# A change to a kernel

A Trainium2 kernel in Tile for eight cores. Each change is traced through the code before it is run; then its result is given, and at the end why.

## The inputs

From the reference program:

~~~python
D_MODEL = 1024
BATCH = 1
SEQ = 256
DEPTH = 2
D_MIX = D_MODEL
CONV_DIM = D_MIX // 4
CONV_K = 3
MLA_HEADS = 8
MLA_NOPE = 64
MLA_ROPE = 32
MLA_V = 64
MLA_Q_RANK = 384
MLA_KV_RANK = 256
LRU_DIM = D_MIX // 4
LRU_BLOCKS = 4
LRU_BW = LRU_DIM // LRU_BLOCKS
LRU_CONV_K = 4
LRU_C = 8.0
ROPE_THETA = 10000.0
Q_BLOCK = 128
D_FF = 3584
N_EXPERTS = 8
TOP_K = 2
N_DENSE = (DEPTH + 1) // 2
N_MOE = DEPTH // 2
DN_ALPHA = (2.0 * DEPTH) ** 0.25
DN_BETA = (8.0 * DEPTH) ** -0.25
LN_EPS = 1e-5
RMS_EPS = 1e-6
IN_SPLITS = (CONV_DIM, CONV_DIM, CONV_DIM, MLA_Q_RANK, MLA_KV_RANK, MLA_ROPE, LRU_DIM, LRU_DIM)
D_IN = sum(IN_SPLITS)
MIX_SPLITS = (CONV_DIM, MLA_HEADS * MLA_V, LRU_DIM)
kernel_name = "hymba_style_conv_mla_rglru_moe_encoder"
~~~

The reference program's inputs, by name, type and shape, before any split over the cores:

~~~text
x: bfloat16 [1, 256, 1024]
ln_in_g: bfloat16 [1024]
ln_in_b: bfloat16 [1024]
w_in: bfloat16 [2, 1024, 1952]
conv_w: bfloat16 [2, 3, 256]
q_norm_g: bfloat16 [2, 384]
w_uq: bfloat16 [2, 384, 768]
kv_norm_g: bfloat16 [2, 256]
w_ukv: bfloat16 [2, 256, 1024]
lru_conv_w: bfloat16 [2, 4, 256]
lru_conv_b: bfloat16 [2, 256]
lru_wa: bfloat16 [2, 2, 4, 64, 64]
lru_ba: bfloat16 [2, 2, 256]
lru_wi: bfloat16 [2, 2, 4, 64, 64]
lru_bi: bfloat16 [2, 2, 256]
lru_lam: bfloat16 [2, 2, 256]
mix_norm_g: bfloat16 [2, 1024]
w_out: bfloat16 [2, 1024, 1024]
ln1_g: bfloat16 [2, 1024]
ln1_b: bfloat16 [2, 1024]
dense_w_gate: bfloat16 [1, 1024, 3584]
dense_w_up: bfloat16 [1, 1024, 3584]
dense_w_down: bfloat16 [1, 3584, 1024]
moe_w_router: bfloat16 [1, 1024, 8]
moe_w_gate: bfloat16 [1, 8, 1024, 3584]
moe_w_up: bfloat16 [1, 8, 1024, 3584]
moe_w_down: bfloat16 [1, 8, 3584, 1024]
ln2_g: bfloat16 [2, 1024]
ln2_b: bfloat16 [2, 1024]
~~~

## The kernel

This version passes the check below. Parts that the changes do not touch are left out, as marked.

~~~python
import ml_dtypes
import numpy as np
from concourse import bass, mybir
F32 = mybir.dt.float32
F16 = mybir.dt.float16
BF16 = mybir.dt.bfloat16
I32 = mybir.dt.int32
ALU = mybir.AluOpType
AF = mybir.ActivationFunctionType
AX = mybir.AxisListType
GROUPS = [list(range(8))]
ALL8 = ("core_a", "core_b", "hbm")
ALPHA = float((2.0 * 2) ** 0.25)
SCALE = float(96 ** -0.5)
def input_shard_spec():
    return {
        "x": (None, ALL8, None),
        "conv_w": (None, None, ALL8),
        "w_uq": (None, None, ALL8),
        "w_ukv": (None, None, ALL8),
        "lru_wa": (None, None, ("core_a", "core_b"), None, "hbm"),
        "lru_wi": (None, None, ("core_a", "core_b"), None, "hbm"),
# ... lines 23 to 54 left out
def kernel(tc, ins, outs):
    nc = tc.nc
    V, S, G, T, Q = nc.vector, nc.scalar, nc.gpsimd, nc.tensor, nc.sync
# ... lines 58 to 65 left out
    def sync_dep(a, b):
        tc.add_manual_dep(
            a.ins, b.ins.name,
            mybir.DependencyInfo(mybir.DependencyClass.Sync, mybir.DependencyReason.DATA),
            reason="pacing",
        )
    from contextlib import ExitStack
    with ExitStack() as es:
# ... lines 74 to 78 left out
        def ps(dt=F32, n=512):
            return pp.tile([128, n], dt, name="psb", tag="psb")
        mxs = ExitStack()
        wk = mxs.enter_context(tc.sbuf_pool(name="mx", bufs=1))
        def r128(ap):
            return ap.rearrange("(k c) -> k c", c=128)
        xin = cp.tile([32, 1024], BF16, name="xin")
        Q.dma_start(out=xin[:], in_=ins["x"][0])
        identb = cp.tile([128, 128], BF16, name="identb")
        Q.dma_start(out=identb[:], in_=bdr[:, 0:128])
        cones = cp.tile([128, 128], F32, name="cones")
        S.dma_start(out=cones[:], in_=cdr[:, 0:128])
        pr0 = cp.tile([16, 128], BF16, name="pr0")
        S.dma_start(out=pr0[0:8, :], in_=r128(ins["ln_in_g"][:]))
        S.dma_start(out=pr0[8:16, :], in_=r128(ins["ln_in_b"][:]))
        identh = cp.tile([128, 128], F16, name="identh")
        ones1 = cp.tile([128, 128], F32, name="ones1")
        it16 = cp.tile([128, 256], F16, name="it16")
        iota, tri16 = it16[:, 0:128], it16[:, 128:256]
        rope = wk.tile([128, 512], F32, name="rope")
        ropeo = wk.tile([64, 32], F32, name="ropeo")
        pr = cp.tile([128, 128], BF16, name="pr", tag="pr")
        pr2 = cp.tile([48, 128], BF16, name="pr2")
        epsb = cp.tile([128, 3], F32, name="epsb")
# ... lines 103 to 106 left out
        V.memset(pr2[:], 0.0)
        state = {"gate": None}
        def gate(*insts):
            state["gate"] = insts
        def ld(out_ap, in_ap, q=None):
            d = (q or Q).dma_start(out=out_ap, in_=in_ap)
            for g_ in state["gate"] or ():
                sync_dep(d, g_)
            return d
        W = [dict() for _ in range(2)]
        def load_lat(l, parts=(0, 1)):
            win = ins["w_in"][l].rearrange("(k p) c -> p k c", p=128)
            W[l].setdefault("lat", [])
            for i in parts:
                t = wp.tile([128, 4, 704], BF16, name="lat%d_%d" % (l, i), tag="D%d" % (3 + i))
                ld(t[:, :, 0:672], win[:, 4 * i:4 * i + 4, 768:1440], Q)
                W[l]["lat"].append(t)
        def swap_rope(l):
            for t in W[l]["lat"]:
                G.tensor_copy(t[:, :, 672:688], t[:, :, 656:672])
                G.tensor_copy(t[:, :, 688:704], t[:, :, 640:656])
        def load_mixer(l, mid=None):
            w = W[l]
            win = ins["w_in"][l].rearrange("(k p) c -> p k c", p=128)
            z = w["z"] = wk.tile([128, 8, 224], BF16, name="z%d" % l)
            uq_ = w["uq"] = wk.tile([128, 3, 128], BF16, name="uq%d" % l)
            w["ukv"] = wk.tile([128, 2, 128], BF16, name="ukv%d" % l)
            hb = (pid % 2) * 32
            def small():
                for nm in ("lru_wa", "lru_wi"):
                    t = wk.tile([96, 2, 32], BF16, name=nm + str(l))
                    w[nm] = t
                    G.memset(t[:], 0.0)
                    src = ins[nm][l, :, 0].rearrange("d r c -> r d c")
                    for r, o in ((0, hb), (64, 32 - hb)):
                        ld(t[r:r + 32], src[bass.ds(o, 32)])
                        yield
            w["small"] = small()
            for j, o in ((4, own32 + 1696), (6, oth32 + 1696), (0, own32), (1, own32 + 256), (2, own32 + 512), (3, own32 + 1440)):
                if j == 1 and mid:
                    mid()
                ld(z[:, :, 32 * j:32 * j + 32], win[:, :, bass.ds(o, 32)])
                if j == 0 and mid:
                    for _ in w["small"]:
                        pass
            ld(uq_[:, :, 0:96], ins["w_uq"][l].rearrange("(k p) c -> p k c", p=128))
            ld(w["ukv"][:], ins["w_ukv"][l].rearrange("(k p) c -> p k c", p=128))
            G.tensor_copy(z[:, :, 160:192], z[:, :, 128:160])
            G.tensor_copy(uq_[:, :, 96:112], uq_[:, :, 80:96])
            G.tensor_copy(uq_[:, :, 112:128], uq_[:, :, 64:80])
        def load_wout(l, halves=(0, 1), mid=None):
            wo = ins["w_out"][l]
            W[l].setdefault("out", [])
            for i in halves:
                t = wp.tile([128, 4, 1024], BF16, name="wout%d_%d" % (l, i), tag="D%d" % (5 + i))
                W[l]["out"].append(t)
                if i == 0 and mid:
                    mid(t)
                    continue
# ... lines 166 to 174 left out
        swap_rope(0)
        Q.dma_start(out=identh[:], in_=hdr[:, 0:128])
        Q.dma_start(out=rope[64:96, :], in_=cdr[64:96, 128:640])
        for j, o in ((0, own32), (2, oth32)):
# ... lines 179 to 184 left out
        G.dma_start(out=pr2[16:22, 64:96], in_=ins["conv_w"][:, :, :].rearrange("l k c -> (l k) c"))
        G.dma_start(out=pr2[32:38, :], in_=ins["q_norm_g"][:, :].rearrange("l (k c) -> (l k) c", c=128))
        G.dma_start(out=pr2[38:42, :], in_=ins["kv_norm_g"][:, :].rearrange("l (k c) -> (l k) c", c=128))
        def late_params():
# ... lines 189 to 191 left out
            for l in range(2):
                mg = ins["mix_norm_g"][l]
                rows = pr[90 + 8 * l:98 + 8 * l, :]
                ld(rows[:, 0:64], mg[256:768].rearrange("(r c) -> r c", c=64))
                yield
                ld(rows[:, 64:96], mg[0:256].rearrange("(r c) -> r c", c=32))
                yield
                ld(rows[:, 96:128], mg[768:1024].rearrange("(r c) -> r c", c=32))
                yield
        def transpose_params(after):
            pt_ps = ps(BF16, 1024)
            t = T.transpose(pt_ps[0:128, 0:128], pr[:], identb[:])
            order(t, after)
            V.tensor_copy(pt[:], pt_ps[:, 0:128])
            return t
        wr = cp.tile([128, 8, 8], BF16, name="wr")
        gmask16 = cp.tile([128, 128], BF16, name="gmask16")
        qmask = cp.tile([128, 128], F32, name="qmask")
        gb4 = wk.tile([4, 2, 2, 128], BF16, name="gb4")
        sel = wk.tile([4, 32, 4], BF16, name="sel")
        gbq = cp.tile([128, 2, 256], BF16, name="gbq")
# ... lines 213 to 216 left out
        dgu = wp.tile([128, 8, 896], BF16, name="dgu", tag="D0")
        dd = wp.tile([128, 4, 1024], BF16, name="dd", tag="D2")
        mg_t, mu_t = {}, {}
        def load_ff(which, j, pool=None):
            ts, src, nm = ((mg_t, gsrc, "mg"), (mu_t, usrc, "mu"))[which]
            t = (pool or wp).tile([128, 8, 512], BF16, name="%s%d" % (nm, j))
            ts[j] = t
            for hf in range(2):
                ld(t[:, 4 * hf:4 * hf + 4, :], src[:, 4 * hf:4 * hf + 4, 512 * j:512 * j + 512])
        pt = cp.tile([128, 128], F32, name="pt")
        pt2 = cp.tile([128, 48], F32, name="pt2")
        pin = cp.tile([128, 16], F32, name="pin")
        x0 = wk.tile([128, 8, 32], F32, name="x0", tag="uu")
        dgc = wk.tile([96, 4, 96], F16, name="dgc")
        dgs = wk.tile([96, 3, 32], F16, name="dgs")
        def load_x0():
            xp_ = ps(BF16, 1024)
            for k in range(8):
                xi = T.transpose(xp_[:, 32 * k:32 * k + 32], xin[:, 128 * k:128 * k + 128], identb[0:32, 0:32])
            warm(3, xi)
            V.tensor_copy(x0[:].rearrange("p k t -> p (k t)"), xp_[:, 0:256])
        def load_pin(after, mm):
            pp_ = ps(BF16, 1024)
            t = T.transpose(pp_[:, 0:16], pr0[:], identb[0:16, 0:16])
            order(t, mm)
            order(S.copy(pin[:], pp_[:, 0:16]), after)
            return t
        def params(mm, dve):
            order(V.tensor_copy(pr2[0:10, 32:64], pr2[0:10, 0:32]), dve)
            pt_ps = ps(BF16, 1024)
            order(T.transpose(pt_ps[0:128, 0:48], pr2[:], identb[0:48, 0:48]), mm)
            V.tensor_copy(pt2[:], pt_ps[:, 0:48])
            build_taps(0, V)
        def build_taps(l, eng):
            for e, t, r, n, o, m in ((G, dgc, slice(0, 96), 4, 4 * l, 96), (eng, dgs, slice(64, 96), 3, 16 + 3 * l, 32)):
                e.tensor_tensor(t[r], identb[r, r].unsqueeze(1).to_broadcast([m, n, m]), pt2[r, o:o + n].unsqueeze(2).to_broadcast([m, n, m]), ALU.mult)
        LN_EPS, RMS_EPS, TINY = (epsb[:, i:i + 1] for i in range(3))
        table = {"ins": None}
        wps = pw.tile([128, 512], F32, name="wps")
        def warm(n, after=None):
            for _ in range(n):
                m = T.matmul(wps[:], identb[:], identb[:].unsqueeze(1).to_broadcast([128, 4, 128]), start=True, stop=True)
                if after is not None:
                    order(m, after)
                after = m
            return after
        def order(a, b):
            tc.add_manual_dep(
                a.ins, b.ins.name,
                mybir.DependencyInfo(mybir.DependencyClass.NoSync, mybir.DependencyReason.DATA),
                reason="activation table order",
            )
        def use_table(name, after=()):
            p = S.preload_act_table_set(name)
            for a in after:
                order(p, a)
            if table["ins"] is not None:
                order(p, table["ins"])
            table["ins"] = p
        def act(*a, **k):
            i = S.activation(*a, **k)
            if table["ins"] is not None:
                order(i, table["ins"])
            return i
        def power(dst, src, eps, p, scale=1.0):
            act(dst, src, AF.Ln, bias=eps, scale=scale)
            return act(dst, dst, AF.Exp, scale=p)
        LNT, TANHT = "natural_log_exp_and_others", "exp_and_others"
# ... lines 285 to 289 left out
        sp = cp.tile([64, 8], F32, name="sp")
        def decay_rates():
            lam = pt2[0:64, 14:16]
            nl, e, w1, d1, ln, mk = (cp.tile([64, 2], F32, name="sp%d" % i) for i in range(6))
            S.activation(nl[:], lam, AF.Abs)
            act(e[:], nl[:], AF.Exp, scale=-1.0)
            V.tensor_scalar(out=w1[:], in0=e[:], scalar1=1.0, scalar2=None, op0=ALU.add)
            V.tensor_scalar(out=d1[:], in0=w1[:], scalar1=1.0, scalar2=None, op0=ALU.subtract)
            V.tensor_scalar(out=mk[:], in0=d1[:], scalar1=0.0, scalar2=None, op0=ALU.is_equal)
            last = act(ln[:], w1[:], AF.Ln)
            V.tensor_add(ln[:], ln[:], mk[:])
            V.tensor_add(d1[:], d1[:], mk[:])
            V.reciprocal(d1[:], d1[:])
            V.tensor_mul(ln[:], ln[:], d1[:])
            V.tensor_mul(ln[:], ln[:], e[:])
            V.tensor_scalar(out=nl[:], in0=lam, scalar1=-1.0, scalar2=0.0, op0=ALU.mult, op1=ALU.max)
            V.tensor_add(ln[:], ln[:], nl[:])
            V.tensor_scalar(out=sp[:, 0:2], in0=ln[:], scalar1=2.0, scalar2=None, op0=ALU.mult)
            V.tensor_scalar(out=sp[:, 6:8], in0=ln[:], scalar1=-4.0, scalar2=None, op0=ALU.mult)
            V.tensor_scalar(out=sp[:, 2:6], in0=pt2[0:64, 10:14], scalar1=0.5, scalar2=None, op0=ALU.mult)
            return last
        xall = [cp.tile([128, 8, 128], F16, name="xall%d" % i, tag="ex0%d" % i) for i in range(2)]
        def xk(k):
            return xall[k // 4][:, :, 32 * (k % 4):32 * (k % 4) + 32]
        yall = wk.tile([128, 8, 32], F32, name="yall")
        def xchg(dst, src, stream, **kw):
            with tc.collective(replica_groups=GROUPS, shared_outs=[dst[:]], sems=1, stream=stream) as cc:
                inc = cc.remote_dma_broadcast_einops(dst[:], src[:], remote_sem=cc.sems[0], **kw)
                cc.wait_inc(cc.sems[0], inc, acquire=[dst[:]])
        def xchg2(dsts, srcs, stream, **kw):
            with tc.collective(replica_groups=GROUPS, shared_outs=[d[:] for d in dsts], sems=len(dsts), stream=stream) as cc:
                incs = [cc.remote_dma_broadcast_einops(d, s_, remote_sem=sem, **kw) for d, s_, sem in zip(dsts, srcs, cc.sems)]
                for d, inc, sem in zip(dsts, incs, cc.sems):
                    cc.wait_inc(sem, inc, acquire=[d[:]])
        def bc(ap, shape, axis):
            return ap.unsqueeze(axis).to_broadcast(shape)
        HALVES = (slice(0, 4), slice(4, 8))
        def layer_norm(r, g, b, nm, make=None, then=None, planes=None, mid=None, hot=0, router=False):
            st = bk.tile([128, 2, 2, 33], F32, name="ln_st")
            if router:
                V.memset(st[:, :, :, 32:33], 0.0)
            sq = bk.tile([128, 8, 32], F32, name="ln_sq")
            p_ = ps()
            n = 33 if router else 32
            if router:
                state["rp"] = rp = ps()
            parts = HALVES if make else (slice(0, 8),)
            for h, ks in enumerate(parts):
                if make:
                    make(h)
                sqi = S.activation(sq[:, ks], r[:, ks], AF.Square)
                V.tensor_reduce(out=st[:, h, 0, 0:32], in_=r[:, ks].rearrange("p k t -> p t k"), axis=AX.X, op=ALU.add)
                V.tensor_reduce(out=st[:, h, 1, 0:32], in_=sq[:, ks].rearrange("p k t -> p t k"), axis=AX.X, op=ALU.add)
            for h in range(len(parts)):
                if router:
# ... lines 345 to 353 left out
            m2 = bk.tile([128, 2, 33], F32, name="ln_m2")
            S.activation(m2[:, 0, 0:n], p_[:, 0:n], AF.Square)
            V.tensor_tensor(m2[:, 1, 0:n], p_[:, n:2 * n], m2[:, 0, 0:n], ALU.subtract)
            rs = bk.tile([128, 33], F32, name="ln_rs")
            state["rs"] = rs
            last = power(rs[:, 0:n], m2[:, 1, 0:n], LN_EPS, -0.5)
            if then:
                use_table(then, [last])
            c = bk.tile([128, 8, 32], F32, name="ln_c")
            sh, shh = [128, 8, 32], [128, 4, 32]
            V.tensor_tensor(c[:], r[:], bc(p_[:, 0:32], sh, 1), ALU.subtract)
            V.tensor_tensor(c[:], c[:], bc(g, sh, 2), ALU.mult)
            xh = bk.tile([128, 8, 32], F16, name="xh", bufs=2)
            for ks in HALVES:
                V.tensor_tensor(c[:, ks], c[:, ks], bc(rs[:, 0:32], shh, 1), ALU.mult)
            for h, ks in enumerate(HALVES):
                state["ln"] = V.tensor_tensor(xh[:, ks], c[:, ks], bc(b[:, ks], shh, 2), ALU.add)
            if router:
                return None, xh
            xchg2([t[:] for t in xall], [xh[:, ks].rearrange("p k t -> p (k t)") for ks in HALVES], "x", repeat="R p f -> S p R f")
            xo = bk.tile([128, 8, 32], F32, name="x_" + nm, tag="xres", bufs=2)
            state["ln"] = (G if planes is None else V).tensor_tensor(xo[:], c[:], bc(b, sh, 2), ALU.add)
            return xo, xh
        def mixer(l, x, xh, after_x, after_l, after_y, pre=None):
            w = W[l]
            gate(state["ln"])
            after_x()
            planes = (xh,)
            if l == 0:
                xl = wk.tile([128, 8, 32], F16, name="xl")
                xli = V.tensor_sub(xl[:], x[:], xh[:])
                planes = (xh, xl)
            npl = len(planes)
            lp = ps()
            for b in range(6):
                m = 128 if b < 5 else 64
                n = 0
                for pl in planes:
                    for k in range(8):
                        li = T.matmul(lp[0:m, 32 * b:32 * b + 32], w["lat"][k // 4][:, k % 4, 128 * b:128 * b + m], pl[:, k, :], start=(n == 0), stop=(n == 8 * npl - 1))
                        n += 1
            if l == 0:
                params(li, xli)
            warm(2, li)
            st = wk.tile([128, 2, 32], F32, name="lat_st")
            sq = wk.tile([128, 5, 32], F32, name="lat_sq", tag="uu")
            lpv = lp[:, 0:192].rearrange("p (b t) -> p b t", b=6)
            S.activation(sq[:, 0:3], lpv[:, 0:3], AF.Square, scale=float((1024 / 384) ** 0.5))
            S.activation(sq[:, 3:5], lpv[:, 3:5], AF.Square, scale=2.0)
            V.tensor_reduce(out=st[:, 0, :], in_=sq[:, 0:3].rearrange("p k t -> p t k"), axis=AX.X, op=ALU.add)
            V.tensor_reduce(out=st[:, 1, :], in_=sq[:, 3:5].rearrange("p k t -> p t k"), axis=AX.X, op=ALU.add)
            p_ = ps()
            T.matmul(p_[:, 0:64], ones_d, st[:].rearrange("p a t -> p (a t)"), start=True, stop=True)
            rs = wk.tile([128, 2, 32], F32, name="lat_rs")
            last = [power(rs[:].rearrange("p a t -> p (a t)"), p_[:, 0:64], RMS_EPS, -0.5)]
            if pre:
                last.append(pre())
            use_table(TANHT, last)
            ln_ = wk.tile([128, 5, 32], F32, name="lat_n", tag="rt")
            lw = wk.tile([128, 5, 32], F16, name="lw%d" % l, tag="lw")
            lr = wk.tile([32, npl, 32], F16, name="lr%d" % l)
            fin = ln_ if l == 0 else lw
            sh = [128, 3, 32]
            V.tensor_tensor(ln_[:, 0:3], lpv[:, 0:3], bc(pt2[:, 32 + 3 * l:35 + 3 * l], sh, 2), ALU.mult)
            sh2 = [128, 2, 32]
            V.tensor_tensor(ln_[:, 3:5], lpv[:, 3:5], bc(pt2[:, 38 + 2 * l:40 + 2 * l], sh2, 2), ALU.mult)
            kr = wk.tile([32, 2, 32], F32, name="kr")
            V.tensor_tensor(kr[:, 0], lp[0:32, 160:192], coso, ALU.mult)
            V.tensor_tensor(kr[:, 1], lp[32:64, 160:192], sino, ALU.mult)
            if l == 0:
                kf = wk.tile([32, 32], F32, name="kf")
                V.tensor_add(kf[:], kr[:, 0], kr[:, 1])
                V.tensor_copy(lr[:, 0], kf[:])
                V.tensor_sub(lr[:, 1], kf[:], lr[:, 0])
            else:
                V.tensor_add(lr[:, 0], kr[:, 0], kr[:, 1])
            V.tensor_tensor(fin[:, 0:3], ln_[:, 0:3], bc(rs[:, 0], sh, 1), ALU.mult)
            lwi = V.tensor_tensor(fin[:, 3:5], ln_[:, 3:5], bc(rs[:, 1], sh2, 1), ALU.mult)
            lh = wk.tile([128, 8, 160], F16, name="lh%d" % l, tag="lh")
            lq = wk.tile([32, 8, 32 * npl], F16, name="lq%d" % l)
            dsts, srcs = [lq[:], lh[:]], [lr[:].rearrange("p a t -> p (a t)"), lw[:].rearrange("p b t -> p (b t)")]
            if l == 0:
                V.tensor_copy(lw[:], ln_[:])
                lo = wk.tile([128, 5, 32], F16, name="lo")
                lwi = V.tensor_sub(lo[:], ln_[:], lw[:])
                ll = wk.tile([128, 8, 160], F16, name="ll")
                dsts.append(ll[:])
                srcs.append(lo[:].rearrange("p b t -> p (b t)"))
            xchg2(dsts, srcs, "l", repeat="R p f -> S p R f")
            gate(lwi)
            after_l()
            lv = [t[:].rearrange("p r (b t) -> p r b t", b=5) for t in ([lh, ll] if l == 0 else [lh])]
            zA, zB = ps(), ps()
            for k in range(8):
                T.matmul(zB[0:96, 0:256], w["z"][:, k, 128:224], xk(k), start=(k == 0), stop=(k == 7))
            for k in range(8):
                T.matmul(zA[:, 0:256], w["z"][:, k, 0:128], xk(k), start=(k == 0), stop=(k == 7))
            Y = wk.tile([128, 256], F32, name="Y")
            t1, t2, t3, t5, t6 = (wk.tile([128, 256], F32, name="mt%d" % i) for i in range(5))
            A = wk.tile([96, 260], F16, name="A")
            xp = wk.tile([96, 260], F16, name="xp")
            V.memset(xp[:, 0:1], 0.0)
            V.memset(xp[:, 257:260], 0.0)
            S.copy(xp[:, 1:257], zB[0:96, 0:256])
            V.memset(A[64:96, 0:1], 0.0)
            V.memset(A[64:96, 257:260], 0.0)
            B, cb = t2[64:96, 0:256], t3[64:96, 0:256]
            S.copy(B, zA[32:64, 0:256])
            V.tensor_tensor(A[64:96, 1:257], zA[64:96, 0:256], B, ALU.mult)
            S.copy(cb, zA[0:32, 0:256])
            xc16 = wk.tile([96, 256], F16, name="xc16")
            xcp = ps()
            for k in range(4):
                T.matmul(xcp[0:96, 0:256], dgc[:, k], xp[:, k:k + 256], start=(k == 0), stop=(k == 3))
            S.activation(xc16[:], xcp[0:96, 0:256], AF.Identity, bias=pt2[0:96, 8 + l:9 + l])
            gp = ps()
            T.matmul(gp[0:64, 0:256], w["lru_wa"][:].rearrange("p d c -> p (d c)"), xc16[:], start=True, stop=True)
# ... lines 471 to 475 left out
            uu = wk.tile([64, 256], F32, name="uu", tag="uu")
            th = [act(ta, gp[0:64, 0:256], AF.Tanh, scale=0.5, bias=sp[:, 2 + l:3 + l])]
            th += [act(sv, ta, AF.Tanh, scale=sp[:, l:l + 1], bias=sp[:, l:l + 1])]
            th += [act(ti, gp[0:64, 256:512], AF.Tanh, scale=0.5, bias=sp[:, 4 + l:5 + l])]
            th += [act(aa, ta, AF.Exp, scale=sp[:, 6 + l:7 + l], bias=sp[:, 6 + l:7 + l])]
            gl, gs, gt = t1[:, 0:256], t5[:, 0:256], t3[:, 0:256]
            r_ = slice(96, 128)
            zg = zA[r_, 0:256]
            S.activation(gs[r_, :], zg, AF.Square, scale=float(0.044715 ** 0.5))
            V.scalar_tensor_tensor(out=gs[r_, :], in0=gs[r_, :], scalar=1.0, in1=zg, op0=ALU.add, op1=ALU.mult)
            th += [act(gt[r_, :], gs[r_, :], AF.Tanh, scale=0.7978845608028654)]
            V.scalar_tensor_tensor(out=uu[:], in0=ti, scalar=1.0, in1=xc16[0:64, :], op0=ALU.add, op1=ALU.mult)
            V.scalar_tensor_tensor(out=uu[:], in0=aa, scalar=1.0, in1=uu[:], op0=ALU.add, op1=ALU.mult)
            V.tensor_tensor(Y[64:96, :], acp[64:96, 0:256], cb, ALU.mult)
            V.scalar_tensor_tensor(out=gl[r_, :], in0=gt[r_, :], scalar=1.0, in1=zg, op0=ALU.add, op1=ALU.mult)
            kps, qps, sws, vps = ps(), ps(), ps(), ps()
            n = 0
            for v in lv:
                for k in range(2):
                    T.matmul(kps[0:64, 0:256], w["ukv"][:, k, 0:64], v[:, :, 3 + k, :], start=(n == 0), stop=(n == 2 * npl - 1))
                    n += 1
            for pl in range(npl):
                T.matmul(kps[64:96, 0:256], identh[0:32, 0:32], lq[:, :, 32 * pl:32 * pl + 32], start=(pl == 0), stop=(pl == npl - 1))
            for dst, rows, c0, c1 in ((qps, slice(0, 96), 0, 96), (sws, slice(64, 96), 96, 128)):
                n = 0
                for v in lv:
                    for k in range(3):
                        T.matmul(dst[rows, 0:256], w["uq"][:, k, c0:c1], v[:, :, k, :], start=(n == 0), stop=(n == 3 * npl - 1))
                        n += 1
            kvc = wk.tile([128, 2, 8, 32], F16, name="kvc")
            for k in range(2):
                G.tensor_copy(kvc[:, k], lv[0][:, :, 3 + k, :])
            for tb in range(2):
                for k in range(2):
                    vi = T.matmul(vps[:, 64 * tb:64 * tb + 64], kvc[:, k, 4 * tb:4 * tb + 4, :].rearrange("p r t -> p (r t)"), w["ukv"][:, k, 64:128], start=(k == 0), stop=(k == 1))
            Kt = wk.tile([96, 256], F32, name="Kt", tag="Kt")
            Qt = wk.tile([96, 256], F32, name="Qt")
            rt = wk.tile([96, 256], F32, name="rt", tag="rt")
            th += [S.copy(Kt[:], kps[0:96, 0:256])]
            use_table(LNT, th)
            power(sq2, sv, TINY[0:64], 0.5, scale=1.0 / 16)
            V.tensor_tensor(Qt[:], qps[0:96, 0:256], cosT, ALU.mult)
            V.tensor_tensor(rt[64:96], sws[64:96, 0:256], sinT, ALU.mult)
            qadd = V.tensor_add(Qt[64:96], Qt[64:96], rt[64:96])
            vs = wk.tile([128, 2, 64], F16, name="vs")
            S.copy(vs[:].rearrange("p a d -> p (a d)"), vps[:, 0:128])
            order(V.tensor_mul(uu[:], uu[:], sq2), qadd)
            h0, h1 = t5[96:128, 0:256], t6[96:128, 0:256]
            scan = V.tensor_tensor_scan(h0, aa[0:32, :], uu[0:32, :], 0.0, ALU.mult, ALU.add)
            mx = wk.tile([128, 2], F32, name="mx")
            sm = wk.tile([128, 2], F32, name="sm")
            dgm = wk.tile([128, 2, 128], F16, name="dgm")
            P = [wk.tile([128, 256], F16, name="P%d" % b) for b in range(2)]
# ... lines 529 to 535 left out
            warm(3, si)
            scan = V.tensor_tensor_scan(h1[:, ::-1], aa[32:64, ::-1], uu[32:64, ::-1], 0.0, ALU.mult, ALU.add)
            order(scan, mxi)
            for b in range(2):
                order(V.reciprocal(sm[:, b:b + 1], sm[:, b:b + 1]), scan)
                V.tensor_scalar(out=dgm[:, b], in0=identh[:], scalar1=sm[:, b:b + 1], scalar2=None, op0=ALU.mult)
            G.tensor_tensor(h0, h0, h1, ALU.add)
            yl = G.tensor_tensor(Y[96:128, :], h0, gl[96:128, :], ALU.mult)
            PT = [wk.tile([128, 256], F16, name="PT%d" % b) for b in range(2)]
            yp = ps()
            for kb in range(2):
# ... lines 547 to 549 left out
                if kb:
                    S.copy(PT[kb][:], ptp[:, 0:256])
                else:
                    V.tensor_copy(PT[kb][:], ptp[:, 0:256])
            for kb in range(2):
# ... lines 555 to 560 left out
            ysq = wk.tile([128, 8, 32], BF16, name="ysq", tag="rt")
            yg = wk.tile([128, 8, 32], F32, name="yg", tag="Kt")
            S.activation(ysq[:], yall[:], AF.Square)
            gate(yi, yl)
            after_y()
            G.tensor_tensor(yg[:], yall[:], bc(pt[:, 90 + 8 * l:98 + 8 * l], [128, 8, 32], 2), ALU.mult)
            p_ = ps()
            for r in range(8):
                yqi = T.matmul(p_[:, 0:32], gmask16[:], ysq[:, r], start=(r == 0), stop=(r == 7))
            warm(3, yqi)
            yv = wk.tile([128, 32], F32, name="yv")
            power(yv[:], p_[:, 0:32], RMS_EPS, -0.5)
            yn = wk.tile([128, 8, 32], F16, name="yn")
            V.tensor_tensor(yn[:], yg[:], bc(yv[:], [128, 8, 32], 1), ALU.mult)
            op = [ps() for _ in range(2)]
            for b in range(8):
                for r in range(8):
                    T.matmul(op[b // 4][:, 32 * (b % 4):32 * (b % 4) + 32], w["out"][r // 4][:, r % 4, 128 * b:128 * b + 128], yn[:, r, :], start=(r == 0), stop=(r == 7))
            res = bk.tile([128, 8, 32], F32, name="res")
            def make(h):
                V.scalar_tensor_tensor(out=res[:, HALVES[h]].rearrange("p k t -> p (k t)"), in0=x[:, HALVES[h]].rearrange("p k t -> p (k t)"), scalar=ALPHA, in1=op[h][:, 0:128], op0=ALU.mult, op1=ALU.add)
            return layer_norm(res, pt[:, 16 + 8 * l:24 + 8 * l], pt[:, 32 + 8 * l:40 + 8 * l], "a%d" % l, make, then=TANHT, hot=6 if l else 12, router=bool(l))
        fall = [cp.tile([128, 8, 128], F16, name="fall%d" % i, tag="ex1%d" % i) for i in range(2)]
        def scatter(pt16):
            xchg2([f[:].rearrange("p r (b t) -> p r b t", b=4) for f in fall], [pt16[:, ks] for ks in HALVES], "f", rearrange="R p b (S t) -> S p R b t")
        def silu_mul(dst, g, u, tmp):
            i = act(tmp, g, AF.Tanh, scale=0.5)
            V.scalar_tensor_tensor(out=tmp, in0=tmp, scalar=1.0, in1=g, op0=ALU.add, op1=ALU.mult)
            V.scalar_tensor_tensor(out=dst, in0=tmp, scalar=0.5, in1=u, op0=ALU.mult, op1=ALU.mult)
            return i
        md = {}
        def load_down(i, a=0, b=4):
            if i == 0 and i not in md:
                t = wp.tile([128, 2, 4, 1024], BF16, name="md01", tag="D0")
                md[0], md[1] = t[:, 0], t[:, 1]
            if i not in md:
                md[i] = wp.tile([128, 4, 1024], BF16, name="md%d" % i, tag="D%d" % i)
            for h in range(a, b, 2):
                e = min(h + 2, b)
                ld(md[i][:, h:e], dsrc[:, 4 * i + h:4 * i + e, :])
        load_x0()
        x, xh = layer_norm(x0, pin[:, 0:8], pin[:, 8:16], "in", planes=1, mid=load_pin, hot=6)
        half = []
        wo0 = ins["w_out"][0]
        def after_gate():
            gate(state["ln"])
            load_wout(0, (0,), half.append)
            ld(half[0][64:96], wo0[0:128].rearrange("(r p) d -> p r d", p=32))
        load_mixer(0, after_gate)
        def quarters():
            for j in range(5):
                for ts, src, nm in ((mg_t, gsrc, "mg"), (mu_t, usrc, "mu")):
                    ts[j] = wp.tile([128, 8, 512], BF16, name="%s%d" % (nm, j))
                    for q in range(4):
                        ld(ts[j][:, 2 * q:2 * q + 2, :], src[:, 2 * q:2 * q + 2, 512 * j:512 * j + 512])
                        yield
        nextq = quarters()
        def load_next(n):
            for _ in range(n):
                next(nextq, None)
        def seg0x():
            ld(half[0][96:128], wo0[768:896].rearrange("(r p) d -> p r d", p=32))
        def seg0l():
            small = late_params()
            def some(n):
                for _ in range(n):
                    next(small, None)
# ... lines 628 to 632 left out
            t = wp.tile([128, 4, 1024], BF16, name="wout0_1", tag="D6")
            W[0]["out"].append(t)
            ld(t[0:64], wo0[512:768].rearrange("(r p) d -> p r d", p=64))
            some(3)
# ... lines 637 to 639 left out
        def seg0y():
            ld(dgu[:, :, 448:896], ins["dense_w_up"][0].rearrange("(k p) c -> p k c", p=128))
            ld(dd[:, 0:3], ins["dense_w_down"][0][0:384].rearrange("(k p) c -> p k c", p=128))
            ld(dd[0:64, 3], ins["dense_w_down"][0][384:448])
            load_lat(1, (0,))
        def segE():
            ld(wr[:], ins["moe_w_router"][0].rearrange("(k p) e -> p k e", p=128))
            load_lat(1, (1,))
            swap_rope(1)
            load_mixer(1)
            load_wout(1)
            ld(it16[:], hdr[:, 128:384])
            ld(qmask[:], cdr[:, 640:768])
            for i, nm in enumerate(("ln2_g", "ln2_b")):
                ld(gb4[:, i], ins[nm][1].rearrange("(f q c) -> q f c", f=2, q=4))
        def segF():
            load_next(7)
        def seg1x():
            load_next(3)
        def seg1l():
            load_next(14)
        wrf, wgc = (bk.tile([128, 8, 8], F32, name=n) for n in ("wrf", "wgc"))
        s2, rsum = (bk.tile([128, 16], F32, name=n) for n in ("s2", "rsum"))
        sh88 = [128, 8, 8]
        def router_weights():
            rw = ps()
            T.matmul(rw[:, 0:16], ones1[:], rsum[:], start=True, stop=True)
            S.copy(s2[:], rw[:, 0:16])
            G.tensor_tensor(wgc[:], wgc[:], bc(s2[:, 0:8], sh88, 1), ALU.subtract)
        def seg1y():
            load_next(12)
        x, xh = mixer(0, x, xh, seg0x, seg0l, seg0y, decay_rates)
        gate(state["ln"])
        segE()
        build_taps(1, G)
        G.tensor_tensor(wgc[:], wr[:], bc(pt[:, 24:32], sh88, 2), ALU.mult)
        G.tensor_tensor(wrf[:], wr[:], bc(pt[:, 40:48], sh88, 2), ALU.mult)
        V.tensor_reduce(out=rsum[:, 0:8], in_=wgc[:].rearrange("p k e -> p e k"), axis=AX.X, op=ALU.add)
        V.tensor_scalar(out=rsum[:, 0:8], in0=rsum[:, 0:8], scalar1=1.0 / 1024, scalar2=None, op0=ALU.mult)
        V.tensor_reduce(out=rsum[:, 8:16], in_=wrf[:].rearrange("p k e -> p e k"), axis=AX.X, op=ALU.add)
        hT = bk.tile([128, 4, 256], F16, name="hT", tag="xt")
        gub = [ps() for _ in range(4)]
        blk = {}
        tmps = [wk.tile([128, 256], F32, name="ft%d" % c, tag=t) for c, t in enumerate(("Kt", "rt", "Qt", "Y"))]
        def ff_up(b, *js):
            for i, j in enumerate(js):
                blk[j] = gub[b][:, 256 * i:256 * i + 256]
            for ks in (range(4), range(4, 8)):
                for i, j in enumerate(js):
                    for k in ks:
                        T.matmul(blk[j], dgu[:, k, 128 * j:128 * j + 128], xk(k), start=(k == 0 and i == 0), stop=(k == 7 and i == len(js) - 1))
        def ff_silu(c):
            m = 128 if c < 3 else 64
            i = act(tmps[c][0:m], blk[c][0:m], AF.Tanh, scale=0.5)
            V.scalar_tensor_tensor(out=tmps[c][0:m], in0=tmps[c][0:m], scalar=1.0, in1=blk[c][0:m], op0=ALU.add, op1=ALU.mult)
            return i
        def ff_mul(q):
            r = slice(64 * (q % 2), 64 * (q % 2) + 64)
            ur = slice(64 - 64 * (q % 2), 128 - 64 * (q % 2))
            V.scalar_tensor_tensor(out=hT[r, q // 2], in0=tmps[q // 2][r], scalar=0.5, in1=blk[(q + 7) // 2][ur], op0=ALU.mult, op1=ALU.mult)
        ff_up(0, 0, 3)
# ... lines 701 to 713 left out
        part = bk.tile([128, 8, 256], F16, name="part")
        dps = [ps() for _ in range(4)]
        fi = []
        def ff_down(b, c):
            m = 128 if c < 3 else 64
            o = 256 * (b % 2)
            return T.matmul(dps[b // 2][:, o:o + 256], dd[0:m, c, 128 * b:128 * b + 128], hT[0:m, c], start=(c == 0 and b % 2 == 0), stop=(c == 3 and b % 2 == 1))
        for c in range(2):
            for b in range(8):
                ff_down(b, c)
        for b2 in range(4):
# ... lines 725 to 727 left out
            for i in range(2):
                fi_ = (V.tensor_copy if i else S.copy)(part[:, 2 * b2 + i], dps[b2][:, 256 * i:256 * i + 256])
                fi.append(fi_)
        scatter(part)
        warm(6, di)
# ... lines 733 to 735 left out
        res = bk.tile([128, 8, 32], F32, name="res")
        for h in range(2):
            for r in range(8):
                fs = T.matmul(fsum[h][:, 0:128], identh[:], fall[h][:, r, :], start=(r == 0), stop=(r == 7))
        V.tensor_copy(sel[:], identb[0:4, 0:4].unsqueeze(1).to_broadcast([4, 32, 4]))
        gbp = ps()
# ... lines 742 to 745 left out
        def make(h):
            V.scalar_tensor_tensor(out=res[:, HALVES[h]].rearrange("p k t -> p (k t)"), in0=x[:, HALVES[h]].rearrange("p k t -> p (k t)"), scalar=ALPHA, in1=fsum[h][:, 0:128], op0=ALU.mult, op1=ALU.add)
        x, xh = layer_norm(res, pt[:, 48:56], pt[:, 64:72], "b0", make, hot=6)
        x, xh = mixer(1, x, xh, seg1x, seg1l, seg1y)
        mxs.close()
        wk = lk = es.enter_context(tc.sbuf_pool(name="lk", bufs=1, reuse_waits="tile"))
        lg = wk.tile([32, 8], F32, name="lg")
        V.scalar_tensor_tensor(out=lg[:], in0=state["rp"][0:32, 0:8], scalar=state["rs"][0:32, 32:33], in1=s2[0:32, 8:16], op0=ALU.mult, op1=ALU.add)
        tp = [ps(F16, 1024) for _ in range(2)]
        for k in range(8):
            T.transpose(tp[k // 4][0:32, 128 * (k % 4):128 * (k % 4) + 128], xh[:, k, :], identh[:])
        xt = bk.tile([32, 1024], F16, name="xt", tag="xt")
        x1i = S.copy(xt[:, 0:512], tp[0][0:32, 0:512])
        m8 = wk.tile([32, 8], F32, name="m8")
        V.max(m8[:], lg[:])
        nm1 = wk.tile([32, 2], F32, name="nm1")
        V.tensor_scalar(out=nm1[:, 0:1], in0=m8[:, 0:1], scalar1=-1.0, scalar2=None, op0=ALU.mult)
        ee = wk.tile([32, 16], F32, name="ee")
        act(ee[:, 0:8], lg[:], AF.Exp, bias=nm1[:, 0:1])
        gates = wk.tile([32, 8], F32, name="gates")
        V.scalar_tensor_tensor(out=ee[:, 8:16], in0=lg[:], scalar=m8[:, 1:2], in1=ee[:, 0:8], op0=ALU.is_ge, op1=ALU.mult, accum_out=nm1[:, 1:2])
# ... lines 767 to 769 left out
        order(x2i, gi)
        sync_dep(x1i, gi)
        C = cp.tile([128, 2], F32, name="C")
        xchg(C, gates, "g", rearrange="R (a h) S -> S (R a) h", sizes=dict(h=2))
        ones16 = cp.tile([128, 128], F16, name="ones16", tag="pr")
        V.memset(ones16[:], 1.0)
        xg = [cp.tile([128, 2, 512], F16, name="xg%d" % i, tag="ex0%d" % i) for i in range(2)]
        xchg2([t[:] for t in xg], [xt[:, 512 * i:512 * i + 512] for i in range(2)], "l", repeat="R (a h) c -> S (R a) h c", sizes=dict(h=2))
        gate(x1i, x2i)
        xq = cp.tile([128, 256], F16, name="xq")
# ... lines 780 to 787 left out
        M = wk.tile([128, 2], F32, name="M")
        M16 = wk.tile([128, 2], F16, name="M16")
        V.tensor_scalar(out=M16[:], in0=C[:], scalar1=0.0, scalar2=None, op0=ALU.is_gt)
        V.tensor_scalar(out=M[:], in0=C[:], scalar1=0.0, scalar2=None, op0=ALU.is_gt)
# ... lines 792 to 794 left out
        slot = wk.tile([128, 8], F32, name="slot")
        V.tensor_copy(slot[:, 4:8], sp_[:, 0:4])
        cnt = wk.tile([128, 1], I32, name="cnt")
# ... lines 798 to 801 left out
        V.tensor_scalar(out=slot[:, 2:4], in0=slot[:, 0:2], scalar1=128.0, scalar2=None, op0=ALU.subtract)
        n_routed = nc.values_load(cnt[0:1, 0:1], min_val=0, max_val=256)
        pout = bk.tile([128, 2, 2, 512], F16, name="pout", tag="part")
        s01 = wk.tile([128, 2, 128], F16, name="s01")
        sg = wk.tile([128, 2, 128], F16, name="sg")
        xe = wk.tile([128, 8, 128], F16, name="xe")
        GT = wk.tile([128, 2, 128], F16, name="GT")
        def route(so):
# ... lines 810 to 813 left out
            for q in range(2):
                gp = ps()
                for i in range(4):
                    b = 4 * q + i
                    for h in range(2):
                        T.matmul(gp[:, 128 * i:128 * i + 128], xg[q][:, h, 128 * i:128 * i + 128], s01[:, h], start=(h == 0), stop=(h == 1))
                (V.tensor_copy if q else S.copy)(xe[:, 4 * q:4 * q + 4].rearrange("p a s -> p (a s)"), gp[:])
            gtp = ps(F16, 1024)
            for h in range(2):
                T.transpose(gtp[:, 128 * h:128 * h + 128], sg[:, h], identh[:])
            V.tensor_copy(GT[:].rearrange("p h t -> p (h t)"), gtp[:, 0:256])
        route(0)
        fe = bk.tile([128, 1024], F16, name="fe", tag="xt")
        def add_rows(o, d):
            S.copy(fe[:, o:o + 512], d[:])
            for h in range(2):
                dp = ps()
                T.matmul(dp[:], GT[:, h], fe[:, o:o + 512], start=True, stop=True)
                dst = pout[:, o // 512, h, :]
                V.tensor_add(dst, dst, dp[:])
        hts = [cp.tile([128, 8, 128], F16, name="hta%d" % i, tag="ex1%d" % i) for i in range(2)]
        hts += [wk.tile([128, 8, 128], F16, name="htb"), wk.tile([128, 4, 128], F16, name="htc")]
        def experts(n):
            for j2 in range(14):
# ... lines 838 to 843 left out
                tmp = bk.tile([128, 256], F32, name="ftmp", tag="ftmp", bufs=2)
# ... lines 845 to 848 left out
            dt_ = [bk.tile([128, 4, 128], F16, name="dt%d" % i, tag=t) for i, t in enumerate(("ln_sq", "ln_c"))]
            def down(i, b, js=range(4)):
                for j in (4 * i + a for a in js):
                    T.matmul(acc[b // 2][:, 128 * (b % 2):128 * (b % 2) + n], md[i][:, j % 4, 128 * b:128 * b + 128], hts[j // 8][:, j % 8, 0:n], start=(j == 0 and b % 2 == 0), stop=(j == 27 and b % 2 == 1))
            def to_rows(g):
                tps = ps(F16, 1024)
                for b in (2 * g, 2 * g + 1):
                    T.transpose(tps[0:n, 128 * (b % 2):128 * (b % 2) + 128], dt_[g // 2][:, b % 4, 0:n], identh[:])
                (V.tensor_copy if g % 2 else S.copy)(fe[0:n, 256 * g:256 * g + 256], tps[0:n, 0:256])
            def to_tokens(g):
                for h in range(2):
                    dp = ps()
                    m = T.matmul(dp[:, 0:256], GT[0:n, h], fe[0:n, 256 * g:256 * g + 256], start=True, stop=True)
                    (V.tensor_copy if h else S.copy)(pout[:, g // 2, h, 256 * (g % 2):256 * (g % 2) + 256], dp[:, 0:256])
                return m
            for i in range(6):
# ... lines 865 to 869 left out
            for g in range(6):
                if g < 4:
                    down(6, 2 * g, (3,))
                    down(6, 2 * g + 1, (3,))
                    (S.copy if g % 2 else V.tensor_copy)(dt_[g // 2][:, 2 * (g % 2):2 * (g % 2) + 2, 0:n], acc[g][:, 0:256].rearrange("p (a s) -> p a s", a=2)[:, :, 0:n])
                if 1 <= g < 5:
                    to_rows(g - 1)
# ... lines 877 to 879 left out
        def overflow():
            route(2)
            d0, d1 = ps(), ps()
            hs = bk.tile([128, 512], F16, name="hs", tag="ln_sq")
            hT2 = bk.tile([128, 4, 128], F16, name="hT2", tag="ln_c")
            for j in range(7):
# ... lines 886 to 889 left out
                for hf in range(2):
                    tmp = bk.tile([128, 256], F32, name="ftmp", tag="ftmp", bufs=2)
                    silu_mul(hs[:, 256 * hf:256 * hf + 256], g_[:, 256 * hf:256 * hf + 256], u_[:, 256 * hf:256 * hf + 256], tmp[:])
                htp = ps(F16, 1024)
                for i in range(4):
                    T.transpose(htp[:, 128 * i:128 * i + 128], hs[:, 128 * i:128 * i + 128], identh[:])
                V.tensor_copy(hT2[:].rearrange("p a s -> p (a s)"), htp[:, 0:512])
                for o, d in ((0, d0), (512, d1)):
                    for i in range(4):
                        T.matmul(d[:], hT2[:, i], md[j][:, i, o:o + 512], start=(j == 0 and i == 0), stop=(j == 6 and i == 3))
            add_rows(0, d0)
            add_rows(512, d1)
# ... lines 902 to 915 left out
        fall = [cp.tile([128, 8, 128], F16, name="fin%d" % i, tag="ex1%d" % i) for i in range(2)]
        xchg2([t[:] for t in fall], [pout[:, f] for f in range(2)], "f", rearrange="R (S a) h (q c) -> S (a h q) R c", sizes=dict(q=4))
        st2 = wk.tile([128, 10], F32, name="st2")
        use_table(LNT, [S.copy(st2[:, 8:9], pout[:, 0, 0, 0:1])])
        rq = bk.tile([128, 256], F32, name="res")
        sqq = bk.tile([128, 256], F32, name="ln_sq")
        mp, mp2 = ps(), ps()
        cols = [slice(128 * f, 128 * f + 128) for f in range(2)]
        p_ = [ps() for _ in range(2)]
        for f in range(2):
            for r in range(8):
                T.matmul(p_[f][:, 0:128], identh[:], fall[f][:, r, :], start=(r == 0), stop=(r == 7))
        for f in range(2):
            V.scalar_tensor_tensor(out=rq[:, cols[f]], in0=xq[:, cols[f]], scalar=ALPHA, in1=p_[f][:, 0:128], op0=ALU.mult, op1=ALU.add, accum_out=st2[:, 2 * f:2 * f + 1])
# ... lines 930 to 935 left out
        V.tensor_scalar(out=neg, in0=mp[:, 0:1], scalar1=-1.0, scalar2=None, op0=ALU.mult)
        vi = V.scalar_tensor_tensor(out=var, in0=mean, scalar=neg, in1=LN_EPS, op0=ALU.mult, op1=ALU.add)
        yq = bk.tile([128, 256], F32, name="ln_c")
        order(V.scalar_tensor_tensor(out=yq[:], in0=rq[:], scalar=mean, in1=gq, op0=ALU.subtract, op1=ALU.mult), vi)
        power(rstd, mp2[:, 0:1], var, -0.5)
        ob = bk.tile([128, 256], BF16, name="ob", tag="xt")
        of = [cp.tile([128, 2, 512], BF16, name="of%d" % f, tag="ex0%d" % f) for f in range(2)]
# ... lines 943 to 948 left out
~~~

## The check

Each version is built for the chip and then run in the instruction-level simulator with its race detector on. The run must end, and the outputs must be finite and agree with the reference within bounds. A version can fail by a data race, a semaphore race, a deadlock, NaN or inf, wrong values, a read of memory that it has not written, or a refusal by the build. The simulator fills memory that was never written with NaN and refuses most reads of bytes that still belong to an earlier tile. Tile gives a tile its slot at its first write; tiles of one tag take their slots in the order in which the code first writes them, while other ready work may be reordered; a deadlock over slots is found when the kernel is built.

## Change 1, to the kernel above

~~~diff
--- before.py
+++ after.py
@@ -123,8 +123,9 @@
                 W[l]["lat"].append(t)
         def swap_rope(l):
             for t in W[l]["lat"]:
-                G.tensor_copy(t[:, :, 672:688], t[:, :, 656:672])
-                G.tensor_copy(t[:, :, 688:704], t[:, :, 640:656])
+                for i in (G.tensor_copy(t[:, :, 672:688], t[:, :, 656:672]), G.tensor_copy(t[:, :, 688:704], t[:, :, 640:656])):
+                    if l:
+                        sync_dep(i, state["ln"])
         def load_mixer(l, mid=None):
             w = W[l]
             win = ins["w_in"][l].rearrange("(k p) c -> p k c", p=128)
@@ -372,7 +373,7 @@
                 return None, xh
             xchg2([t[:] for t in xall], [xh[:, ks].rearrange("p k t -> p (k t)") for ks in HALVES], "x", repeat="R p f -> S p R f")
             xo = bk.tile([128, 8, 32], F32, name="x_" + nm, tag="xres", bufs=2)
-            state["ln"] = (G if planes is None else V).tensor_tensor(xo[:], c[:], bc(b, sh, 2), ALU.add)
+            state["ln"] = V.tensor_tensor(xo[:], c[:], bc(b, sh, 2), ALU.add)
             return xo, xh
         def mixer(l, x, xh, after_x, after_l, after_y, pre=None):
             w = W[l]
@@ -409,40 +410,33 @@
             if pre:
                 last.append(pre())
             use_table(TANHT, last)
-            ln_ = wk.tile([128, 5, 32], F32, name="lat_n", tag="rt")
-            lw = wk.tile([128, 5, 32], F16, name="lw%d" % l, tag="lw")
-            lr = wk.tile([32, npl, 32], F16, name="lr%d" % l)
+            ln_ = wk.tile([128, 168], F32, name="lat_n", tag="rt")
+            lw = wk.tile([128, 168], F16, name="lw%d" % l, tag="lw")
             fin = ln_ if l == 0 else lw
+            lnv, finv = (t[:, 0:160].rearrange("p (b t) -> p b t", b=5) for t in (ln_, fin))
             sh = [128, 3, 32]
-            V.tensor_tensor(ln_[:, 0:3], lpv[:, 0:3], bc(pt2[:, 32 + 3 * l:35 + 3 * l], sh, 2), ALU.mult)
+            V.tensor_tensor(lnv[:, 0:3], lpv[:, 0:3], bc(pt2[:, 32 + 3 * l:35 + 3 * l], sh, 2), ALU.mult)
             sh2 = [128, 2, 32]
-            V.tensor_tensor(ln_[:, 3:5], lpv[:, 3:5], bc(pt2[:, 38 + 2 * l:40 + 2 * l], sh2, 2), ALU.mult)
+            V.tensor_tensor(lnv[:, 3:5], lpv[:, 3:5], bc(pt2[:, 38 + 2 * l:40 + 2 * l], sh2, 2), ALU.mult)
             kr = wk.tile([32, 2, 32], F32, name="kr")
             V.tensor_tensor(kr[:, 0], lp[0:32, 160:192], coso, ALU.mult)
             V.tensor_tensor(kr[:, 1], lp[32:64, 160:192], sino, ALU.mult)
-            if l == 0:
-                kf = wk.tile([32, 32], F32, name="kf")
-                V.tensor_add(kf[:], kr[:, 0], kr[:, 1])
-                V.tensor_copy(lr[:, 0], kf[:])
-                V.tensor_sub(lr[:, 1], kf[:], lr[:, 0])
-            else:
-                V.tensor_add(lr[:, 0], kr[:, 0], kr[:, 1])
-            V.tensor_tensor(fin[:, 0:3], ln_[:, 0:3], bc(rs[:, 0], sh, 1), ALU.mult)
-            lwi = V.tensor_tensor(fin[:, 3:5], ln_[:, 3:5], bc(rs[:, 1], sh2, 1), ALU.mult)
-            lh = wk.tile([128, 8, 160], F16, name="lh%d" % l, tag="lh")
-            lq = wk.tile([32, 8, 32 * npl], F16, name="lq%d" % l)
-            dsts, srcs = [lq[:], lh[:]], [lr[:].rearrange("p a t -> p (a t)"), lw[:].rearrange("p b t -> p (b t)")]
+            for q in range(4):
+                V.tensor_add(fin[32 * q:32 * q + 32, 160:168], kr[:, 0, 8 * q:8 * q + 8], kr[:, 1, 8 * q:8 * q + 8])
+            V.tensor_tensor(finv[:, 0:3], lnv[:, 0:3], bc(rs[:, 0], sh, 1), ALU.mult)
+            lwi = V.tensor_tensor(finv[:, 3:5], lnv[:, 3:5], bc(rs[:, 1], sh2, 1), ALU.mult)
+            lall = [wk.tile([128, 8, 168], F16, name="lh%d" % l, tag="lh")]
+            srcs = [lw]
             if l == 0:
                 V.tensor_copy(lw[:], ln_[:])
-                lo = wk.tile([128, 5, 32], F16, name="lo")
+                lo = wk.tile([128, 168], F16, name="lo")
                 lwi = V.tensor_sub(lo[:], ln_[:], lw[:])
-                ll = wk.tile([128, 8, 160], F16, name="ll")
-                dsts.append(ll[:])
-                srcs.append(lo[:].rearrange("p b t -> p (b t)"))
-            xchg2(dsts, srcs, "l", repeat="R p f -> S p R f")
+                lall.append(wk.tile([128, 8, 168], F16, name="ll"))
+                srcs.append(lo)
+            xchg2([t[:] for t in lall], [t[:] for t in srcs], "l", repeat="R p f -> S p R f")
             gate(lwi)
             after_l()
-            lv = [t[:].rearrange("p r (b t) -> p r b t", b=5) for t in ([lh, ll] if l == 0 else [lh])]
+            lv = [t[:, :, 0:160].rearrange("p r (b t) -> p r b t", b=5) for t in lall]
             zA, zB = ps(), ps()
             for k in range(8):
                 T.matmul(zB[0:96, 0:256], w["z"][:, k, 128:224], xk(k), start=(k == 0), stop=(k == 7))
@@ -494,8 +488,11 @@
                 for k in range(2):
                     T.matmul(kps[0:64, 0:256], w["ukv"][:, k, 0:64], v[:, :, 3 + k, :], start=(n == 0), stop=(n == 2 * npl - 1))
                     n += 1
-            for pl in range(npl):
-                T.matmul(kps[64:96, 0:256], identh[0:32, 0:32], lq[:, :, 32 * pl:32 * pl + 32], start=(pl == 0), stop=(pl == npl - 1))
+            kq = kps[64:96, 0:256].rearrange("p (r q t) -> p q r t", r=8, q=4)
+            for q in range(4):
+                rows = slice(32 * q, 32 * q + 32)
+                for pl in range(npl):
+                    T.matmul(kq[:, q], identh[rows, rows], lall[pl][rows, :, 160:168], start=(q == 0 and pl == 0), stop=(q == 3 and pl == npl - 1))
             for dst, rows, c0, c1 in ((qps, slice(0, 96), 0, 96), (sws, slice(64, 96), 96, 128)):
                 n = 0
                 for v in lv:
~~~

### Trace

1. The diff, hunk by hunk.
- `swap_rope`: the two GpSimd copies per `lat` tile get `sync_dep(i, state["ln"])` when `l` is 1.
- `layer_norm`: the write of `xo` always runs on VectorE.
- `mixer`, latents: `ln_` (tag `rt`) and `lw` (tag `lw`) become `[128, 168]`, with views of columns 0:160. `lr`, `kf` and `lq` go. Four adds put the rotated key into columns 160:168 of the four quadrants. `lh` (tag `lh`) and `ll` become `[128, 8, 168]`. The "l" exchange loses one destination and one semaphore.
- `lv` takes columns 0:160.
- `kps[64:96]` is filled by four groups of matmuls from partitions 32q:32q+32 instead of from partitions 0:32 alone.

2. Does the new dependency have a producer, and can it close a cycle? `swap_rope(0)` runs with `l` = 0, so `state["ln"]` is not read there. `swap_rope(1)` runs in `segE()`, after `mixer(0, ...)` returned from `layer_norm`, where `state["ln"]` is the VectorE add into `xo`. That add needs only `c` and `b`, not the `lat` tiles of layer 1. The edge runs from an earlier VectorE instruction to a later GpSimd one, so no cycle forms.

3. Does moving `xo` to VectorE break an operand rule? `c` and `xo` are SBUF F32, and `b` is the same broadcast already used by the VectorE add into `xh`. All start at partition 0. The final value of `state["ln"]` is now a VectorE instruction, and `gate` uses it through the same `sync_dep`. Legal.

4. Are all bytes of the widened tiles written before they are read? For `l` = 0, `fin` is `ln_`: `finv[:, 0:3]` and `finv[:, 3:5]` cover columns 0:160, and the adds cover 160:168 on partitions 0:32, 32:64, 64:96 and 96:128. `V.tensor_copy(lw[:], ln_[:])` and the subtraction into `lo` therefore read 168 written columns on 128 partitions. For `l` = 1, `fin` is `lw`; the same writes fill it. `ln_[:, 160:168]` stays unwritten there, but only `lnv` is read. Closed by the loop `for q in range(4)`.

5. Are the four adds legal? Both inputs are `kr`, partitions 0:32, in one quadrant, so the Trainium skill's hang condition for two SBUF inputs in different quadrants does not apply. The output starts at 0, 32, 64 or 96, with 32 partitions. Columns: q = 0 takes t = 0..7, q = 1 takes 8..15, q = 3 takes 24..31. Precision at `l` = 0 is as before: an F32 sum, an F16 head and an F16 remainder. At `l` = 1 the sum is written once in F16, as `lr` was.

6. Does the exchange keep its shapes? `xchg2` gets `[128, 168]` sources and `[128, 8, 168]` destinations under `"R p f -> S p R f"`, with one semaphore for each through `sems=len(dsts)`. Each wait acquires its own destination. The key columns now arrive with the tile that carries them, so the removed wait on `lq` guarded nothing that is still read. Slots: `ln_` takes 672 bytes in a slot that `rt` already makes 1024 bytes. `lh` and `ll` grow by 128 bytes each, and `lq` and `lr` vanish. Space needs no sum.

7. Does `lv` still index correctly? `t[:, :, 0:160]` has row step 168, and splitting 160 into 5 × 32 gives `v[:, :, 3 + k, :]` at columns 96 + 32k. The `kvc` copies use the same view. No stray bytes enter.

8. Do the new matmuls place the right values? `kq` splits 256 columns as r = 8, q = 4, t = 8, so trip q writes column 32r + 8q + t. The old form wrote 32r + t with t up to 31, so the columns agree. `identh[rows, rows]` for q = 2 is rows and columns 64:96, a diagonal block and so a 32×32 identity. The output is `[32, 8, 8]`, 64 columns, and the moving operand is `[32, 8, 8]`. Values agree.

9. Do the written bits work with a single start? In layer 0, q = 0, pl = 0 has start true: it clears the bits of the whole bank in quadrant 2 and writes its 64 columns. q = 0, pl = 1 adds. q = 1, pl = 0 finds its columns' bits clear and overwrites, then pl = 1 adds. q = 3, pl = 1 carries the stop. In layer 1 each q writes once. `kps[0:64]` lies in quadrants 0 and 1, outside the zero region. The accumulation holds if the writes land one after another.

10. Do they land one after another? The stationary and moving operands start at SBUF partition 0, 32, 64 and 96 for q = 0, 1, 2, 3, with K = 32. By the Trainium skill on TensorE, the row tile follows from those start partitions, and matmuls in distinct row groups run concurrently, about 4 ns apart. The output start partition 64 fixes column tile 64 for all. So trip q = 0 uses tile (0, 64), q = 1 uses (32, 64), q = 3 uses (96, 64), all writing PSUM partitions 64:96 of the single bank held by `kps`.

11. Is disjointness of columns enough? The Trainium skill on PSUM says different row tiles may not access one bank at the same time, that software must synchronize them, and that two TensorE writes from different row tiles of one tiling mode into one bank × quadrant raise the collision, with error at four or more fp32 columns per matmul. Here each has 64 columns. The address within the bank does not matter.

12. Does anything order q = 0, pl = 1 before q = 1, pl = 0? They are adjacent on TensorE in code order. The loop adds no semaphore, `order` or `sync_dep`. Tile gives two TensorE instructions on one bank queue order only, and queue order does not stop row groups from overlapping. Program-order start and end does not separate them either: the skill's overlap figure has all four tiles streaming together. The old loop used `identh[0:32, 0:32]` and partitions 0:32 for every `pl`, one row tile only, so it had no such pair. The pairs q = 0/1, 1/2 and 2/3 all have the fault, in both layers.

13. Other neighbours: the `kps[0:64]` matmuls before the loop use all 128 rows and write quadrants 0 and 1, and the `qps` matmuls after it go to another PSUM tile. Neither adds a conflict in quadrant 2.

14. Weighing. Dependencies, written bytes, shapes, exchange and accumulation bits all close. What remains is the set of four row tiles writing one bank and quadrant with nothing between them, met in layer 0 on every schedule that keeps the loop's matmuls adjacent. The values would be right if the simulator completed the matmuls strictly one by one, which leaves some chance of passing. The forecast is a PSUM bank conflict at `T.matmul(kq[:, q], ...)`, between q = 0 and q = 1.

Verdict before the run: it fails with a data race (chance of passing: 32 in 100).

### Result

The version failed with a data race.

~~~text
concourse.bass_interp.WorkerRaceCondition: Worker process crashed during simulation: 1 (exit code 1), 3 (exit code 1), 5 (exit code 1), 7 (exit code 1)
Worker 1 raised bass_rust.PsumBankConflict: PSUM bank conflict (core 0): PE WRITE(psb_507) and the earlier PE WRITE(psb_507) both use PSUM bank 3, partitions 64-95, and nothing orders them: the earlier instruction is PE instruction #298 and engine PE is only synchronized with PE instructions through #276. PSUM collision: two Tensor Engine matmuls from different row tiles (stationary operands at SBUF partitions 0 and 32, tiling mode 32x32) write the same PSUM bank quadrant (partitions 64-95 and 64-95) without ordering. The PE array runs different row tiles of one tiling mode concurrently; on tr [cut]
Prior Instruction I-516 :  PE Matmult out=[dt.float32@psb_507_set+32768:[[512, 32], [32, 8], [1, 8]]] in=[dt.float16@ll_420_set+160:[[1344, 32], [168, 8], [1, 8]], dt.float16@identh_123_set:[[128, 32], [1, 32]]] start_tensor_calc=False stop_tensor_calc=False tile_size=(32, 32) tile_position=(0, 64) ldweights=False  layer=timed_kernel
Current Instruction I-517 :  PE Matmult out=[dt.float32@psb_507_set+32776:[[512, 32], [32, 8], [1, 8]]] in=[dt.float16@lh0_416_set+43168:[[1344, 32], [168, 8], [1, 8]], dt.float16@identh_123_set+4128:[[128, 32], [1, 32]]] start_tensor_calc=False stop_tensor_calc=False tile_size=(32, 32) tile_position=(32, 64) ldweights=False  layer=timed_kernel
Prior Instruction Traceback:
File "kernel.py", line 668, in kernel
x, xh = mixer(0, x, xh, seg0x, seg0l, seg0y, decay_rates)
File "kernel.py", line 495, in mixer
T.matmul(kq[:, q], identh[rows, rows], lall[pl][rows, :, 160:168], start=(q == 0 and pl == 0), stop=(q == 3 and pl == npl - 1))
~~~

## Trying a fix

Steps 10 to 12 found this fault. I-516 (q = 0, pl = 1, tile (0, 64)) and I-517 (q = 1, pl = 0, tile (32, 64)) both write bank 3, partitions 64-95, unordered. All trips need one row tile, as a 128-row contraction gives.

~~~diff
--- before.py
+++ after.py
@@ -493,5 +493,5 @@
                 rows = slice(32 * q, 32 * q + 32)
                 for pl in range(npl):
-                    T.matmul(kq[:, q], identh[rows, rows], lall[pl][rows, :, 160:168], start=(q == 0 and pl == 0), stop=(q == 3 and pl == npl - 1))
+                    T.matmul(kq[:, q], identh[:, rows], lall[pl][:, :, 160:168], start=(q == 0 and pl == 0), stop=(q == 3 and pl == npl - 1))
             for dst, rows, c0, c1 in ((qps, slice(0, 96), 0, 96), (sws, slice(64, 96), 96, 128)):
                 n = 0
~~~

Every trip now contracts over all 128 partitions, so all eight matmuls of layer 0 and all four of layer 1 share one row tile and queue order suffices. Columns 32q:32q+32 of identh pick partition 32q + m and multiply the other, fully written and finite, partitions by zero. Output, start flag and space are unchanged. The 128-by-32 form already serves sws. The remaining risk is a later fault that the stopped run never reached. Chance of passing: 88 in 100.

The patched version passed the check.

The pass confirms that giving every matmul of the loop a 128-row contraction cures the conflict with the new column layout kept. "All trips need one row tile" is too strong: a PSUM tile for each row tile would also remove the conflict. The patched version was not run on a chip.

## Why change 1 failed

The Trainium skill on PSUM decides the case: TensorE writes from different row tiles of one tiling mode into one bank and quadrant must be ordered, whatever their columns. Before the change, `identh[0:32, 0:32]` and `lq` kept these writes in one row tile, where queue order is enough. The hazard is one of the chip as well: the skill measured error 1004 at four or more fp32 columns per matmul.

The trace in hindsight. Steps 10 to 12 decided it and hold.

Recounted: the four row starts are 0, 32, 64 and 96; each matmul writes 8 × 8 = 64 columns, and q = 1 starts 8 columns after q = 0.

Step 14 left open whether strict completion order would let the version pass. The detector reported the pair because nothing orders it, and the run ended there, before the outputs were compared. Step 9's accumulation under a single start is supported by the patched version, which keeps the same start and stop flags and gives outputs within bounds. The deciding steps rest on printed lines.

To carry over. When matmuls into one PSUM quadrant and bank are changed to take operands of fewer than 128 rows from different start partitions, compare their row tiles: different row tiles of one tiling mode need an ordering between them even where the columns are disjoint.
